# A change to a kernel

A Trainium2 kernel in raw Bass. Each change is traced through the code before it is run; then its result is given, and at the end why.

## The inputs

From the reference program:

~~~python
D_MODEL = 4096
BATCH = 1
SEQ = 256
DEPTH = 1
MLA_HEADS = 16
Q_LORA_RANK = 1024
KV_LORA_RANK = 512
QK_NOPE_DIM = 128
QK_ROPE_DIM = 64
QK_HEAD_DIM = QK_NOPE_DIM + QK_ROPE_DIM
V_HEAD_DIM = 128
MLA_WIDTH = MLA_HEADS * V_HEAD_DIM
ROPE_THETA = 10000.0
Q_BLOCK = 128
DIL_GROUPS = ((128, 1), (512, 4), (2048, 16))
N_DIL_GROUPS = 3
DSWA_HEADS_PER_GROUP = 8
DSWA_HEADS = N_DIL_GROUPS * DSWA_HEADS_PER_GROUP
DSWA_HEAD_DIM = 128
DSWA_QKV_WIDTH = DSWA_HEADS * DSWA_HEAD_DIM
DSWA_WIDTH = DSWA_HEADS_PER_GROUP * DSWA_HEAD_DIM
REL_BUCKETS = 32
REL_MAX_DISTANCE = 1024
DEEPNORM_ALPHA = (2.0 * DEPTH) ** 0.25
DEEPNORM_BETA = (8.0 * DEPTH) ** -0.25
LN_EPS = 1e-5
RMS_EPS = 1e-6
NEG_INF = -1e30
IN_SPLITS = (
    Q_LORA_RANK,
    KV_LORA_RANK + QK_ROPE_DIM,
    DSWA_QKV_WIDTH,
    DSWA_QKV_WIDTH,
    DSWA_QKV_WIDTH,
    MLA_WIDTH,
    DSWA_WIDTH,
    D_MODEL,
    D_MODEL,
)
IN_WIDTH = sum(IN_SPLITS)
DSWA_V_START = IN_OFFSETS[3]
~~~

The reference program's inputs, by name, type and shape:

~~~text
x: float32 [1, 256, 4096]
emb_ln_g: float32 [4096]
emb_ln_b: float32 [4096]
rel_bias: float32 [32, 24]
w_in: float32 [1, 4096, 22080]
q_a_norm_g: float32 [1, 1024]
w_q_b: float32 [1, 1024, 3072]
kv_a_norm_g: float32 [1, 512]
w_kv_b: float32 [1, 512, 4096]
w_o_mla: float32 [1, 2048, 4096]
w_o_dswa: float32 [1, 1024, 4096]
w_out: float32 [1, 4096, 4096]
ln_g: float32 [1, 4096]
ln_b: float32 [1, 4096]
~~~

## The kernel

This version passes the check below. Parts that the changes do not touch are left out, as marked.

~~~python
import numpy as np
from contextlib import ExitStack, contextmanager
import concourse.bass as bass
from concourse import mybir
F32 = mybir.dt.float32
F32R = mybir.dt.float32r
ALU = mybir.AluOpType
ACT = mybir.ActivationFunctionType
AX = mybir.AxisListType
P = 128
D = 4096
SEQ = 256
TT = SEQ // P
Q_RANK, KV_RANK = 1024, 512
# ... lines 15 to 27 left out
COL_DQ = COL_KVA + KV_RANK + ROPE
# ... lines 29 to 34 left out
RES, LEN = TT, P
NDR, NDL = 2 * RES - 1, 2 * LEN - 1
ROWLEN = NDR * NDL
PITCH = 768
CW = 512
RING = 4
XPARTS = D // CW
AHEAD = 3
Z_CUTS = (0, 2, 4, 8, 16, 24, 32)
WARM = 3
KT = D // P
QUAD = CW // HD
UNIT_Q = 2 * QHD
KV_PAIRS, OTHER_PAIRS, GATE_PAIRS = 6, 4, 7
PAIRS = KV_PAIRS + OTHER_PAIRS + GATE_PAIRS
QUADS = KT // 2
BLOCK_COLS = [COL_DK + CW * n for n in range(2 * KV_PAIRS)] + [COL_DQ + 4 * CW, COL_DQ + 5 * CW, COL_GD, COL_GD + CW] \
    + [COL_GM + CW, COL_GM + 2 * CW, COL_GM + 3 * CW, COL_RD + 7 * CW] \
    + [COL_RM + CW * n for n in range(8)] + [COL_RD + CW * n for n in range(1, 7)]
# ... lines 54 to 63 stand in the diff
    return (0, 2)[g] if g < 2 else (g - NQ + 1) % HIS
def hi_user_before(g):
    users = [n for n in range(max(0, g - 2 * HIS), g) if hi_buffer(n) == hi_buffer(g)]
    return users[-1] if users else None
def sevens_before(g):
    return sum(is_seven(n) for n in range(g))
def splits_before(g):
    return g + sevens_before(g)
def pair_loads(p):
    return [(0, 2, BLOCK_COLS[2 * p])] if BLOCK_COLS[2 * p + 1] == BLOCK_COLS[2 * p] + CW else \
        [(i, 1, BLOCK_COLS[2 * p + i]) for i in range(2)]
def quad_arrivals(g):
    return 16 * sum(len(pair_loads(n // QUADS)) for n in range(g % RAWS, g + 1, RAWS))
def first_sums(g):
    return 16 * sum(is_seven(n) for n in range(g % RAWS, g + 1, RAWS))
def gated_pieces(p):
    if p < KV_PAIRS + OTHER_PAIRS - 1:
        return ()
    return (1, 2) if p == KV_PAIRS + OTHER_PAIRS - 1 else (1, 2, 4)
# ... lines 83 to 93 left out
def bucket_table():
# ... lines 95 to 103 left out
    for g, (window, dil) in enumerate(GROUPS):
# ... lines 105 to 111 left out
class Section:
    def __init__(self, name, turns, chunks):
        self.name, self.turns, self.chunks = name, turns, chunks
        self.per_slot, self.per_chunk = sum(c.slots for c in chunks), len(chunks)
def sections():
# ... lines 117 to 121 left out
    half = (KV_RANK + ROPE) // 2
# ... lines 123 to 126 left out
    out = [
        Section("start", None,
                [full(COL_QA, 0, "hT")]
                + [Chunk("in", COL_KVA + half * n, 0, "h", KT // 2, 2, half, s) for n, s in ((0, "qa0"), (1, "kva0"))]
                + [full(COL_QA + CW, 0, "kva1")]),
# ... lines 132 to 144 left out
    for s in out:
        s.slot0, s.chunk0 = slot, chunk
        slot += s.per_slot * (s.turns or 1)
        chunk += s.per_chunk * (s.turns or 1)
        assert s.slot0 % RING == 0 and s.per_slot % RING == 0
        assert s.turns is None or s.per_chunk % 2 == 0
    return out, slot, chunk
SECTIONS, NSLOTS, NCHUNKS = sections()
SEC = {s.name: s for s in SECTIONS}
# ... lines 154 to 162 left out
def slots_of(section):
    n = 0
    for ci, c in enumerate(section.chunks):
        for j in range(c.slots):
            yield c, ci, j, n
            n += 1
class Steps:
    def __init__(self, engine, sem):
        self.engine, self.sem, self.n, self.i, self.per = engine, sem, 0, None, 0
    def enter(self, i, per):
        self.i, self.per, self.base = i, per, self.n
    def leave(self, turns_):
        if self.i is not None:
            assert self.n - self.base == self.per, (self.sem, self.n - self.base)
            self.n = self.base + self.per * turns_
            self.i = None
    def done(self, ins):
        ins.then_inc(self.sem, 1)
        self.n += 1
    def wait(self):
# ... lines 183 to 189 stand in the diff
ROWS = ROWS_LO + 3
def z_piece_of(k):
    return [n for n, end in enumerate(Z_CUTS[1:]) if k < end][0]
def bias_dmas(head):
    return TT if head < QUAD else 1
def bias_arrivals(head):
    return 16 * sum(bias_dmas(n) for n in range(head + 1) if n % 2 == head % 2)
def program(nc, x, emb_g, emb_b, rel_bias, w_in, qa_g, w_qb, kva_g, w_kvb, w_om, w_od, w_out, ln_g, ln_b, out):
    ident_c = nc.inline_tensor(np.eye(P, dtype=np.float32), name="identity_const").ap()
    rope_c = nc.inline_tensor(rope_table(), name="rope_const").ap()
    bucket_c = nc.inline_tensor(bucket_table(), name="bucket_const").ap()
    group_c = nc.inline_tensor(np.repeat(np.eye(NG, dtype=np.float32), GH, axis=1), name="group_const").ap()
# ... lines 202 to 207 stand in the diff
        base = (nc.sbuf_base + 31) // 32 * 32
# ... lines 209 to 218 stand in the diff
        oper_lo = sb("oper_lo", OPER + 32 * K, [P, KT, SEQ], F32R)
        w_raw = sb("w_raw", RINGS, [P, RING, 2 * CW])
        w_hi = sb("w_hi", RINGS + 16 * K, [P, RING, 2 * CW], F32R)
        w_lo = sb("w_lo", RINGS + 32 * K, [P, RING, 2 * CW], F32R)
        x_sb = sb("x_sb", R_A, [P, TT, D])
        am_hi = sb("am_hi", R_A, [P, MLA_HEADS, SEQ], F32R)
        am_lo = sb("am_lo", R_A + 16 * K, [P, MLA_HEADS, SEQ], F32R)
        resid = sb("resid", R_A, [P, TT, D])
        bucket_sb = sb("bucket_sb", R_B, [BUCKETS + NG, ROWLEN])
# ... lines 228 to 242 stand in the diff
        b_hi = sb("b_hi", R_B, [P, GH, SEQ], F32R)
        b_lo = sb("b_lo", R_B + 8 * K, [P, GH, SEQ], F32R)
        ln_g_row = sb("ln_g_row", R_B, [P, D])
        h_val = sb("h_val", R_C, [P, 4, SEQ])
        gm_sb = sb("gm_sb", R_C, [P, TT, MLA_W])
# ... lines 248 to 253 stand in the diff
        v_sb = sb("v_sb", R_C + 27 * K, [P, TT, 2, HD])
        qn_hi = sb("qn_hi", R_C + 29 * K, [P, 2, SEQ], F32R)
        a_sb = sb("a_sb", R_C, [P, TT, CW])
        dv_sb = sb("dv_sb", R_C + 4 * K, [P, TT, CW])
        dqT = sb("dqT", R_C + 8 * K, [P, QUAD, SEQ])
        dkT = sb("dkT", R_C + 12 * K, [P, QUAD, SEQ])
        o_sb = sb("o_sb", R_C + 16 * K, [P, NG, TT, QUAD, HD])
        gate_sb = sb("gate_sb", R_C + 28 * K, [P, TT, CW])
        dk_sb = sb("dk_sb", R_C + 28 * K, [P, TT, CW])
        ln_raw = sb("ln_raw", R_C, [ROWS, D])
        ln_rows_sb = sb("ln_rows_sb", R_C + 16 * K, [ROWS, D], F32R)
        o = SMALL
        ident = sb("ident", o, [P, P])
        rope_sb = sb("rope_sb", o + 512, [P, 2, TT, ROPE])
        kpeT = sb("kpeT", o + 1536, [P, SEQ], F32R)
        NV = 2 * KT + Q_RANK // P + KV_RANK // P
        gains = sb("gains", o + 2560, [P, NV])
        stat = sb("stat", o + 2880, [P, 16])
        pair = sb("pair", o + 3264, [P, TT, 2])
# ... lines 273 to 280 left out
        kva_sb = sb("kva_sb", TAIL + 1024, [P, TT, KV_RANK + ROPE])
# ... lines 282 to 293 left out
        qrope = sb("qrope", R_C + 31 * K, [P, TT, 2, ROPE])
# ... lines 295 to 298 left out
        stage = [sb(f"stage{n}", R_B + (4 + 8 * n) * K, [P, TT, CW]) for n in range(2)]
# ... lines 300 to 306 left out
        acc = [ctx.enter_context(nc.psum_tensor(f"acc{n}", [P, TT, CW], F32)) for n in range(2)]
        BK = [ctx.enter_context(nc.psum_tensor(f"bank{n}", [P, CW], F32)) for n in range(4)]
        bA, bB, bC, bD = BK
        def sem(name):
            return ctx.enter_context(nc.semaphore(name))
        w_loaded = [sem(f"w_loaded{n}") for n in range(RING)]
        w_hi_ready, w_lo_ready, slot_done, acc_free = (sem(n) for n in ("w_hi_ready", "w_lo_ready", "slot_done", "acc_free"))
        x_loaded = [sem(f"x_loaded{n}") for n in range(XPARTS)]
        consts_loaded, bias_in = sem("consts_loaded"), sem("bias_in")
        vector_step, pool_step, sqrt_ready, var_ready = (sem(n) for n in ("vector_step", "pool_step", "sqrt_ready", "var_ready"))
        gains_ps, gains_ready = sem("gains_ps"), sem("gains_ready")
        z_ready, hT_ps, hT_hi, hT_val, hT_lo = (sem(n) for n in ("z_ready", "hT_ps", "hT_hi", "hT_val", "hT_lo"))
        rows_ps, rows_ready, rows_ready2, rows_stored = (sem(n) for n in ("rows_ps", "rows_ready", "rows_ready2", "rows_stored"))
        sumsq_ready, normed, nT_ps, nT_hi, nT_val, nT_lo = (sem(n) for n in ("sumsq_ready", "normed", "nT_ps", "nT_hi", "nT_val", "nT_lo"))
        kpe_roped, kpe_ps, kpe_hi_ready, kpe_lo_ready = (sem(n) for n in ("kpe_roped", "kpe_ps", "kpe_hi_ready", "kpe_lo_ready"))
        gate_sig, gm_loaded, gm_gated = sem("gate_sig"), sem("gm_loaded"), sem("gm_gated")
        (q_evac, q_roped, qnT_ps, qpT_ps, knT_ps, qn_hi_ready, qp_hi_ready, kn_hi_ready, qk_lo_ready, scores, negmax, probs_ready,
         probsT_ps, probsT0, probsT1, o_ps, gated_ready, gT_ps, am_hi_ready, am_lo_ready) = (
            sem(n) for n in ("q_evac", "q_roped", "qnT_ps", "qpT_ps", "knT_ps", "qn_hi_ready", "qp_hi_ready", "kn_hi_ready",
                             "qk_lo_ready", "scores", "negmax", "probs_ready", "probsT_ps", "probsT0", "probsT1", "o_ps",
                             "gated_ready", "gT_ps", "am_hi_ready", "am_lo_ready"))
        (dT_ps, dTA_ready, dTB_ready, dscores, dnegmax, dprobs_ready, dprobsT_ps, dprobsT_ready, do_ps, do_ready,
         mdiff_ready, mexp_ready, mix_ready, bT_ps, b_hi_ready, b_lo_ready) = (
            sem(n) for n in ("dT_ps", "dTA_ready", "dTB_ready", "dscores", "dnegmax", "dprobs_ready", "dprobsT_ps",
                             "dprobsT_ready", "do_ps", "do_ready", "mdiff_ready", "mexp_ready", "mix_ready", "bT_ps",
                             "b_hi_ready", "b_lo_ready"))
        dk_loaded, dv_loaded, dq_loaded, gd_loaded, ym_stored = (
            sem(n) for n in ("dk_loaded", "dv_loaded", "dq_loaded", "gd_loaded", "ym_stored"))
        sig_m_loaded, ym_loaded = ([sem(f"{name}{n}") for n in range(2)] for name in ("sig_m_loaded", "ym_loaded"))
        bias_loaded = [sem(f"bias_loaded{n}") for n in range(2)]
        (r_sig, merged, mT_ps, m_hi, m_lo, h_done, ln_zeroed, ln_raw_loaded, ln_hi, ln_lo,
         last_ps, last_taken, shift_ready, shift_ps, shift_rows_ready, offsets_ps, y_done, stored) = (
            sem(n) for n in ("r_sig", "merged", "mT_ps", "m_hi", "m_lo", "h_done",
# ... lines 340 to 346 stand in the diff
            sem(n) for n in ("t_step", "t_made", "t_hi_ready", "t_lo_ready", "sum_step", "sums_ready", "q_hi_ready", "q_lo_ready",
                             "quad_done", "p1_out", "u_done", "c_done", "c_gated", "blocks_stored", "fourth_stored", "raw_free",
                             "sig_d_loaded"))
        emb_loaded, x_again, ln_g_loaded = ([sem(f"{name}{n}") for n in range(2)] for name in ("emb_loaded", "x_again", "ln_g_loaded"))
        x_rows = x[0].rearrange("(p t) d -> p t d", t=TT)
        out_rows = out[0].rearrange("(p t) d -> p t d", t=TT)
        weights = {"in": w_in[0], "qb": w_qb[0], "kvb": w_kvb[0], "om": w_om[0], "od": w_od[0], "out": w_out[0]}
        left = {"h": (oper_hi, oper_lo), "qa": (qa_hi, qa_lo), "kva": (kva_hi, kva_lo), "am": (am_hi, am_lo),
                "b": (b_hi, b_lo)}
        block = ctx.enter_context(nc.Block())
        def tok(t):
            return slice(t * P, (t + 1) * P)
        def offsets(t, n):
            return (acc[0][:, 0, :], acc[0][:, 1, :], bA[:, :], bB[:, :], bC[:, :], acc[1][:, 0, :], acc[1][:, 1, :])[(t * LAST_BLOCKS + n) % 7]
        def store(engine, t, first, n):
            cols = slice(first * CW, (first + n) * CW)
            engine.wait_ge(y_done, t * LAST_BLOCKS + first + n)
            engine.dma_start(out_rows[:, t, cols], resid[:, t, cols]).then_inc(stored, 16)
        side_banks = [b[:, :] for b in BK]
        acc_banks = [acc[n][:, t, :] for n in range(2) for t in range(TT)]
# ... lines 367 to 370 left out
        def slot_index(section, i, n):
            return at(i, section.per_slot, section.slot0 + n)
        def chunk_index(section, i, ci):
            return at(i, section.per_chunk, section.chunk0 + ci)
        def wait_slot_done(engine, section, i, n):
            engine.wait_ge(slot_done, at(i, section.per_slot, section.slot0 + n + 1))
        def wait_before_rewrite(engine, semaphore, section, i, n):
            if i is not None or section.slot0 + n >= RING:
                engine.wait_ge(semaphore, at(i, section.per_slot, section.slot0 + n - RING + 1))
        def merge_block(i, c):
            return 7 if c.side == "yd_last" else int(c.side[2:])
        def merged_tiles(i, c, j):
            return slice(4 * merge_block(i, c) + 2 * (j - 2), 4 * merge_block(i, c) + 2 * (j - 1))
        def chunk_ahead(si, n):
            s = SECTIONS[si]
            if n < s.per_slot:
                return [c for c, ci, j, m in slots_of(s) if m == n][0]
            if si + 1 == len(SECTIONS) or s.name == "start":
                return None
            c = SECTIONS[si + 1].chunks[0]
            assert s.turns is None or (c.kt, c.width) == (s.chunks[0].kt, s.chunks[0].width)
            return c
        @block.sync
        def _(sp):
            for n in range(XPARTS):
                cols = slice(n * D // XPARTS, (n + 1) * D // XPARTS)
                sp.dma_start(x_sb[:, :, cols], x_rows[:, :, cols]).then_inc(x_loaded[n], 16)
            sp.wait_ge(x_loaded[XPARTS - 4], 16)
            def quad_loads():
                for g in range(NQ):
# ... lines 401 to 410 stand in the diff
                        sp.wait_ge(raw_free, g - RAWS - (g - RAWS) // QUADS)
                    for i, n, col in pair_loads(p):
                        rows = w_in[0][2 * q * P:(2 * q + 2) * P, col:col + n * CW]
                        sp.dma_start(q_raw[g % RAWS].rearrange("p (a i) n -> p a (i n)", a=2)[:, :, i * CW:(i + n) * CW],
                                     rows.rearrange("(a p) n -> p a n", p=P)).then_inc(q_loaded[g % RAWS], 16)
                sp.wait_ge(quad_done, NQ - 2)
            for s in SECTIONS:
                if s.name == "gates":
                    quad_loads()
                with turns(nc, sp, s) as i:
                    first = [c.col if i is None else sp.snap(i * c.per + c.col) for c in s.chunks]
                    bare = [m for c, _, j, m in slots_of(s) if i is not None and j == 0 and c.col == 0]
                    for c, ci, j, n in slots_of(s):
                        if n not in bare:
                            wait_before_rewrite(sp, w_lo_ready, s, i, n + 1 if n + 1 in bare else n)
                        if s.name == "gates" and n == 3:
                            sp.wait_ge(quad_done, NQ - 1)
                        rows = weights[c.w][j * c.kt * P:(j + 1) * c.kt * P]
                        cols = rows[:, bass.ds(first[ci], c.width)]
                        ring = w_raw[:, n % RING, 0:c.kt * c.width].rearrange("p (a n) -> p a n", a=c.kt)
                        sp.dma_start(ring, cols.rearrange("(a p) n -> p a n", p=P)).then_inc(w_loaded[n % RING], 16)
            for piece in LAST_STORES[0::2]:
                store(sp, *piece)
            sp.wait_ge(stored, 16 * len(LAST_STORES))
        @block.tensor
        def _(pe):
            def product(s, i, c, ci, j, n):
                if j == 0 and (i is not None or s.chunk0 + ci >= 2):
                    pe.wait_ge(acc_free, at(i, s.per_chunk, s.chunk0 + ci - 1))
                pe.wait_ge(w_lo_ready, at(i, s.per_slot, s.slot0 + n + 1))
                hi, lo = left[c.left]
                result = acc[(s.chunk0 + ci) % 2]
# ... lines 443 to 452 left out
                ins.then_inc(slot_done, 1)
# ... lines 454 to 457 left out
            def direct_quad(p, q):
                g = p * QUADS + q
                raw_lo, hi = q_low[g % RAWS], q_hi[hi_buffer(g)]
                banks = direct_banks(p)
                pe.wait_ge(q_lo_ready, splits_before(g + 1))
                if q:
# ... lines 464 to 466 left out
                    ins.then_inc(raw_free, 1)
                    for i, t, a in parts:
                        y, k = banks[2 * i + t], 2 * q + a
                        pe.matmul(y, oper_hi[:, k, tok(t)], hi[:, 2 * a + i, :], start=False, stop=False)
                        ins = pe.matmul(y, oper_lo[:, k, tok(t)], hi[:, 2 * a + i, :], start=False, stop=q == QUADS - 1 and a == 1)
# ... lines 472 to 485 left out
            def seven_quad(p, q):
                g, n = p * QUADS + q, SEVEN.index(q)
                raw_lo, hi = q_low[g % RAWS], q_hi[hi_buffer(g)]
                sum_lo = q_sum_low[sevens_before(g) % 2]
                first, last = n == 0, n == len(SEVEN) - 1
                p2, p3, p4, x = direct_banks(p)
                p1, p6, p7, p5 = mixed_banks(p)
                if p == 0 and first:
                    pe.wait_ge(acc_free, 4)
                    pe.wait_ge(t_lo_ready, len(SEVEN))
# ... lines 496 to 499 left out
                four = ((p1, oper_hi[:, k1, tok(0)], oper_lo[:, k1, tok(0)]), (p5, t_hi[:, n, 0, :], t_lo[:, n, 0, :]),
                        (p2, oper_hi[:, k2, tok(0)], oper_lo[:, k2, tok(0)]), (p4, t_hi[:, n, 3, :], t_lo[:, n, 3, :]))
                for m, (y, b_hi_, b_lo_) in enumerate(four):
                    ins = pe.matmul(y, b_hi_, raw_lo[:, m, :], start=m < 2 and first, stop=False)
                ins.then_inc(raw_free, 1)
                for m, (y, b_hi_, b_lo_) in enumerate(four):
# ... lines 506 to 508 left out
                three(p6, t_hi[:, n, 2, :], t_lo[:, n, 2, :], hi[:, 4, :], sum_lo[:, 0, :], first, last)
                three(p7, t_hi[:, n, 1, :], t_lo[:, n, 1, :], hi[:, 5, :], sum_lo[:, 1, :], first, last)
                three(p3, oper_hi[:, k2, tok(1)], oper_lo[:, k2, tok(1)], hi[:, 6, :], sum_lo[:, 2, :], False, False).then_inc(quad_done, 1)
            def column_pairs():
                pe.wait_ge(nT_val, KV_RANK // P)
                pe.wait_ge(kpe_lo_ready, 1)
                for p in range(PAIRS):
                    for q in range(QUADS):
                        if q in SEVEN:
# ... lines 518 to 522 left out
            def last_slots(s, j0):
                for t in range(TT):
                    for j in range(j0, KT // 2):
                        if t == 0:
                            pe.wait_ge(w_lo_ready, s.slot0 + j + 1)
                        for a in range(2):
                            k, y = 2 * j + a, acc[1][:, t, :]
# ... lines 530 to 545 left out
            def first_product(j, c):
# ... lines 547 to 552 left out
                for a in range(2):
                    for t in range(TT):
                        y, k = acc[0][:, t, :], 2 * j + a
# ... lines 556 to 560 left out
                for a in range(2):
                    for t in range(TT):
                        y, k = acc[0][:, t, :], 2 * j + a
                        ins = pe.matmul(y, oper_lo[:, k, tok(t)], wh[a], start=False, stop=k == KT - 1)
                ins.then_inc(slot_done, 1)
# ... lines 566 to 582 left out
            def mla_side(step, unit1, head1, chunks):
                if step == 1:
                    pe.wait_ge(q_roped, unit1)
                    pe.wait_ge(acc_free, chunks)
# ... lines 587 to 630 left out
            def heads_T(g, i, free):
                pe.wait_ge(acc_free, free)
# ... lines 633 to 635 left out
                for n, (src, bank) in enumerate(((dk_sb, bA), (dk_sb, bB), (a_sb, bC), (a_sb, bD))):
# ... lines 637 to 675 left out
            def side(s, i, c, ci, j):
                if c.side == "qa0" and j == 2:
                    bias_rows()
                elif c.side == "kva1":
# ... lines 680 to 685 left out
                    if j == 8:
                        pe.wait_ge(kpe_roped, 1)
                        for t in range(TT):
                            ins = pe.transpose(bC[0:ROPE, tok(t)], kva_sb[:, t, KV_RANK:KV_RANK + ROPE], ident)
                        ins.then_inc(kpe_ps, 1)
                elif c.side == "qa1":
# ... lines 692 to 694 left out
                    if 6 <= j < 10:
                        norm_pair(qa_sb, j - 6, j - 4)
                elif c.side == "gm0" and j == 0:
                    pe.wait_ge(kpe_lo_ready, 1)
                elif c.side in ("mla", "mla_kv", "mla_last"):
                    step = j + 4 if c.side == "mla_kv" else j
                    unit = i if i is not None else MLA_HEADS // 2 - (1 if c.side == "mla_last" else 2)
                    mla_side(step, unit + 1, unit * 2 + 1, unit * 2 + SEC["mla"].chunk0)
# ... lines 703 to 716 left out
                        for t in range(TT):
                            f = 2 * (j - 2) + hh
                            ins = pe.transpose(BK[j - 2][:, hh * SEQ + t * P:hh * SEQ + (t + 1) * P],
                                               ym[merge_block(i, c) % 2][:, t, f * P:(f + 1) * P], ident)
                    ins.then_inc(mT_ps, 1)
            pe.wait_ge(consts_loaded, 80)
            pe.transpose(bD[:, 0:NV], vecs[:, :], ident[0:NV, 0:NV]).then_inc(gains_ps, 1)
            pe.wait_ge(x_loaded[XPARTS - 2], 16)
            for n in range(WARM):
                pe.matmul(bC[:, :], ident[:, :], ident.rearrange("p (a n) -> p a n", a=1).broadcast_to([P, CW // P, P]), start=True, stop=True)
            for s in SECTIONS:
                if s.name == "gates":
                    column_pairs()
                with turns(nc, pe, s) as i:
                    for c, ci, j, n in slots_of(s):
                        if c.side == "hT":
                            if j == 1:
                                pe.wait_ge(gains_ready, 1)
                            first_product(j, c)
# ... lines 736 to 741 stand in the diff
                            pe.wait_ge(b_lo_ready, GH // 2)
                        if s.name == "out0":
                            pe.wait_ge(m_lo, j + 1)
                        if s is SECTIONS[-1] and j >= c.slots - RING:
                            if j == c.slots - RING:
                                last_slots(s, j)
                            continue
                        product(s, i, c, ci, j, n)
                        side(s, i, c, ci, j)
            def shift_to_rows(t):
                pe.wait_ge(shift_ready, t + 1)
                pe.transpose(bD[0:ROWS, tok(t)], shift_cols[:, t, 0:ROWS], ident).then_inc(shift_ps, 1)
            def offset_block(t, n):
                e = t * LAST_BLOCKS + n
                if e == 0:
                    pe.wait_ge(ln_lo, 4)
                pe.wait_ge(shift_rows_ready, t + 1)
                if e in (5, 6):
                    pe.wait_ge(last_taken, e - 4)
# ... lines 761 to 772 left out
        def _(act):
# ... lines 774 to 778 left out
            def split_hi(s, i, c, n):
                act.wait_ge(w_loaded[n % RING], at(i, s.per_slot // RING * 16, ((s.slot0 + n) // RING + 1) * 16))
                wait_before_rewrite(act, slot_done, s, i, n)
# ... lines 782 to 800 left out
            def t_high(n):
                act.wait_ge(t_made, n + 1)
                act.activation(t_hi[:, n, :, :], t_val[:, :, :], ACT.Copy).then_inc(t_hi_ready, 1)
            def quad_high(g):
                r, h = g % RAWS, hi_buffer(g)
                if hi_user_before(g) is not None:
                    act.wait_ge(quad_done, hi_user_before(g) + 1)
                elif g:
                    act.wait_ge(w_lo_ready, SEC["start"].per_slot)
                    act.wait_ge(slot_done, SEC["start"].per_slot - 1)
                if is_seven(g):
# ... lines 812 to 814 left out
                act.activation(q_hi[h][:, 0:4, :], q_raw[r][:, :, :], ACT.Copy).then_inc(q_hi_ready, 1)
                if is_seven(g):
                    act.wait_ge(sums_ready, sevens_before(g) + 1)
                    act.activation(q_hi[h][:, 4:7, :], q_sum[sevens_before(g) % 2][:, :, :], ACT.Copy).then_inc(q_hi_ready, 1)
            def first_product_out(p):
                act.wait_ge(quad_done, p * QUADS + QUADS - 1)
# ... lines 821 to 824 left out
            def gate_pair(p):
                for n in gated_pieces(p):
                    c = {1: c_sb[3], 2: c_sb[2], 4: c_first[:, :, :]}[n]
                    act.wait_ge(c_done, 4 * p + n)
                    act.activation(c, c, ACT.Sigmoid).then_inc(c_gated, 1)
            def column_pairs():
                for g in range(NQ):
                    p, q = g // QUADS, g % QUADS
# ... lines 833 to 838 left out
                act.wait_ge(quad_done, NQ - 1)
                for n in range(AHEAD):
                    split_hi(SEC["gates"], None, SEC["gates"].chunks[0], n)
                gate_pair(PAIRS - 1)
            def norm_val(gain0, b, event):
                act.wait_ge(nT_ps, event + 1)
                for a in range(2):
                    k = 2 * b + a
                    if event >= 2:
                        act.wait_ge(nT_lo, 2 * event + a - 3)
# ... lines 849 to 875 left out
            def att(g, i, j):
                kw = SEQ if g == 0 else P
                if j == 2:
                    for n, (dst, bank) in enumerate(((dkT, bA), (dqT, bC))):
# ... lines 880 to 894 left out
            def side(s, i, c, ci, j, n):
                if (c.side, j) in T_STEPS:
                    t_high(T_STEPS.index((c.side, j)))
# ... lines 898 to 900 left out
                elif c.side == "qa0" and j == 2:
# ... lines 902 to 904 left out
                elif c.side == "kva1":
                    if j == 1:
                        act.wait_ge(acc_free, 3)
                        sums_of_squares(kva_sb, KV_RANK, 0)
# ... lines 909 to 915 left out
                elif c.side == "qa1":
                    if j == 1:
                        act.wait_ge(qa_loaded, 16)
                        sums_of_squares(qa_sb, Q_RANK, 1)
# ... lines 920 to 927 left out
                elif c.side == "gm0" and j == 0:
                    wait_slot_done(act, s, i, n - 1)
                    act.activation(gm_sb[:, :, 0:CW], acc[(s.chunk0 + ci - 1) % 2][:, :, :], ACT.Sigmoid).then_inc(gate_sig, 1)
# ... lines 931 to 950 left out
                elif c.side == "rd0" and j == 0:
                    wait_slot_done(act, s, i, n - 1)
                    act.activation(sig_d, acc[(s.chunk0 + ci - 1) % 2][:, :, :], ACT.Sigmoid).then_inc(r_sig, 1)
# ... lines 954 to 976 left out
            for si, s in enumerate(SECTIONS):
# ... lines 978 to 994 left out
        def _(dve):
            steps = Steps(dve, vector_step)
            def split_lo(s, i, c, n):
                dve.wait_ge(w_hi_ready, at(i, s.per_slot, s.slot0 + n + 1))
                wait_before_rewrite(dve, slot_done, s, i, n)
# ... lines 1000 to 1027 left out
            def evacuate(s, i, n, pieces):
# ... lines 1029 to 1031 left out
                ins.then_inc(acc_free, 1)
            def t_values(n):
                k = 2 * SEVEN[n]
# ... lines 1035 to 1037 left out
                dve.tensor_tensor(h_pair[:, :, :], oper_hi[:, k:k + 2, :].bitcast(F32), oper_lo[:, k:k + 2, :].bitcast(F32),
                                  ALU.add).then_inc(t_step, 1)
                b11, b12, b21, b22 = (h_pair[:, a, tok(t)] for a in range(2) for t in range(TT))
                t1, t3, t2, t4 = (t_val[:, m, :] for m in range(4))
# ... lines 1042 to 1049 left out
            def t_low(n):
                dve.wait_ge(t_hi_ready, n + 1)
                dve.tensor_tensor(t_lo[:, n, :, :], t_val[:, :, :], t_hi[:, n, :, :].bitcast(F32), ALU.subtract).then_inc(t_lo_ready, 1)
            def quad_sums(g):
                r, m = g % RAWS, sevens_before(g)
                raw, out_ = q_raw[r], q_sum[m % 2]
                dve.wait_ge(s1_made[r], first_sums(g))
                if m >= 2:
                    before = [n for n in range(g) if is_seven(n)][-2]
# ... lines 1059 to 1063 left out
            def quad_low(g):
                r, h = g % RAWS, hi_buffer(g)
                dve.wait_ge(q_hi_ready, splits_before(g) + 1)
                if is_seven(g):
                    dve.wait_ge(sums_ready, sevens_before(g) + 1)
                dve.tensor_tensor(q_low[r], q_raw[r], q_hi[h][:, 0:4, :].bitcast(F32), ALU.subtract).then_inc(q_lo_ready, 1)
                if is_seven(g):
# ... lines 1071 to 1073 left out
            def mixed_out(p):
                p1, p6, p7, p5 = mixed_banks(p)
                c0, c1, c2, c3 = c_sb
                dve.wait_ge(p1_out, p + 1)
                dve.tensor_tensor(c1, c0, p6, ALU.add).then_inc(u_done, 1)
                dve.wait_ge(u_done, 4 * p + 1)
                dve.tensor_tensor(c2, c1, p7, ALU.add).then_inc(u_done, 1)
                dve.wait_ge(u_done, 4 * p + 2)
                dve.tensor_tensor(c1, c1, p5, ALU.add).then_inc(u_done, 1)
                dve.tensor_tensor(c3, c2, p5, ALU.add).then_inc(u_done, 1)
            def direct_out(p):
                p2, p3, p4, x = direct_banks(p)
                c0, c1, c2, c3 = c_sb
                dve.wait_ge(quad_done, (p + 1) * QUADS)
                dve.wait_ge(u_done, 4 * (p + 1))
                dve.tensor_tensor(c3, x, c3, ALU.add).then_inc(c_done, 1)
                dve.tensor_tensor(c2, p4, c2, ALU.add).then_inc(c_done, 1)
                dve.tensor_tensor(c0, p2, c0, ALU.add).then_inc(c_done, 1)
                dve.tensor_tensor(c1, p3, c1, ALU.add).then_inc(c_done, 1)
# ... lines 1093 to 1111 stand in the diff
                direct_out(PAIRS - 1)
                split_lo(SEC["gates"], None, SEC["gates"].chunks[0], 2)
            def scale_latent(src, width, event, part):
                if part == 0:
                    dve.wait_ge(sumsq_ready, TT * event)
                    dve.tensor_scalar(stat[:, 0:2], stat[:, 4:6], 1.0 / width, RMS_EPS, ALU.mult, ALU.add).then_inc(var_ready, 1)
                elif part == 1:
                    after_root(event + 1)
                else:
                    for t in range(TT):
                        ins = dve.tensor_scalar(src[:, t, 0:width], src[:, t, 0:width], stat[:, 6 + t:7 + t], None, ALU.mult)
                    ins.then_inc(normed, 1)
            def norm_split(hi, lo, b, event):
                for a in range(2):
                    k, v = 2 * b + a, n_val[:, (2 * event + a) % 4, :]
                    dve.wait_ge(nT_val, 2 * event + a + 1)
                    dve.tensor_copy(hi[:, k, :], v).then_inc(nT_hi, 1)
                    dve.wait_ge(nT_hi, 2 * event + a + 1)
                    dve.tensor_tensor(lo[:, k, :], v, hi[:, k, :].bitcast(F32), ALU.subtract).then_inc(nT_lo, 1)
            def silu(dst, src, sigmoids):
                dve.wait_ge(gate_sig, sigmoids)
                dve.tensor_tensor(dst, dst, src, ALU.mult).then_inc(acc_free, 1)
# ... lines 1134 to 1171 left out
            def evacuate_q(s, i, n):
                wait_slot_done(dve, s, i, n - 1)
                a = acc[SEC["unit0"].chunk0 % 2][:, :, 0:UNIT_Q].rearrange("p t (h d) -> p t h d", h=2)
                unit1 = at(i, 1, {"unit0": 1, "mla": 2, "mla7": 8}[s.name])
                dve.tensor_copy(q_nope, a[:, :, :, 0:NOPE])
                dve.tensor_copy(q_rope, a[:, :, :, NOPE:QHD]).then_inc(acc_free, 1)
            def evacuate_kv(s, i, n):
                wait_slot_done(dve, s, i, n - 1)
                a = acc[(SEC["unit0"].chunk0 + 1) % 2][:, :, :].rearrange("p t (h x d) -> p t h x d", h=2, x=2)
# ... lines 1181 to 1183 left out
                ins.then_inc(acc_free, 1)
            def att(g, s, i, j):
                kw = SEQ if g == 0 else P
                if j == 2:
                    for n, (dst, bank) in enumerate(((dkT, bB), (dqT, bD))):
# ... lines 1189 to 1216 left out
            def side(s, i, c, ci, j, n):
                prev = acc[(s.chunk0 + ci - 1) % 2]
                free1 = chunk_index(s, i, ci)
                if (c.side, j) in T_STEPS:
                    t_values(T_STEPS.index((c.side, j)))
                if (c.side, j - 1) in T_STEPS:
                    t_low(T_STEPS.index((c.side, j - 1)))
# ... lines 1224 to 1228 left out
                elif c.side == "kva0":
                    half = (KV_RANK + ROPE) // 2
                    if j == 0:
                        evacuate(s, i, n, [(kva_sb[:, :, 0:half], prev[:, :, 0:half])])
                elif c.side == "kva1":
                    half = (KV_RANK + ROPE) // 2
                    if j == 0:
                        evacuate(s, i, n, [(kva_sb[:, :, half:2 * half], prev[:, :, 0:half])])
                    if j in (3, 4, 5):
                        scale_latent(kva_sb, KV_RANK, 1, j - 3)
                    if j in (6, 7):
                        norm_split(kva_hi, kva_lo, j - 6, j - 6)
# ... lines 1241 to 1244 left out
                elif c.side == "qa0":
                    if j == 0:
                        evacuate(s, i, n, [(qa_sb[:, :, 0:CW], prev[:, :, :])])
# ... lines 1248 to 1251 left out
                elif c.side == "qa1":
                    if j in (3, 4, 5):
                        scale_latent(qa_sb, Q_RANK, 2, j - 3)
# ... lines 1255 to 1291 left out
                elif c.side == "rd0" and j == 0:
                    dve.wait_ge(r_sig, 1)
                    dve.sem_inc(acc_free, 1)
                elif c.side[:2] == "yd":
                    if j == 0:
# ... lines 1297 to 1301 left out
                        dve.tensor_tensor(sig_d, prev[:, :, :], sig_d, ALU.mult).then_inc(acc_free, 1)
                        dve.wait_ge(ym_loaded[block % 2], 16 * (block // 2 + 1))
                        dve.wait_ge(acc_free, free1)
# ... lines 1305 to 1343 left out
            def residual(s, i, n, block0, prev):
                dve.wait_ge(slot_done, at(i, s.per_slot, s.slot0 + n))
                blocks = SEC["out"].per_chunk
# ... lines 1347 to 1349 left out
                dve.scalar_tensor_tensor(out=y, in0=y, scalar=ALPHA, in1=prev[:, :, :], op0=ALU.mult,
                                         op1=ALU.add).then_inc(acc_free, 1)
                dve.wait_ge(acc_free, at(i, blocks, SEC["out0"].chunk0 + block0 + 1))
# ... lines 1353 to 1361 left out
            def gated_out(s, i, n, m, prev):
                wait_slot_done(dve, s, i, n - 1)
                dve.wait_ge(sig_m_loaded[m % 2], at(i, 32, 16 * (m // 2 + 1)))
                dve.tensor_tensor(stage[m % 2], prev[:, :, :], stage[m % 2], ALU.mult).then_inc(acc_free, 1)
# ... lines 1366 to 1433 left out
            for si, s in enumerate(SECTIONS):
# ... lines 1435 to 1444 left out
            def last_stats(t):
# ... lines 1446 to 1450 left out
                dve.scalar_tensor_tensor(out=y, in0=y, scalar=ALPHA, in1=acc[1][:, t, :], op0=ALU.mult,
# ... lines 1452 to 1499 left out
        def _(pool):
# ... lines 1501 to 1525 left out
                    off = ROWLEN - 1 - ((n - t) * NDL + 2 * (LEN - 1))
                    src = bass.AP(tensor=bias_rows_d.tensor, offset=first + off, ap=[[1, P], [NDL, n], [1, P]])
                    pool.dma_start(dst, src).then_inc(bias_loaded[b], 16)
            pool.wait_ge(rows_ready, 1)
            pool.wait_ge(rows_ready2, 1)
            pool.wait_ge(bias_in, 64)
            pool.dma_start(bias_rows_d[:, 0:ROWLEN], rowsb[:, 0:ROWLEN]).then_inc(rows_stored, 16)
            pool.wait_ge(normed, 1)
            rotate(kva_sb[:, :, KV_RANK:KV_RANK + ROPE], ropet, kpe_roped, None)
            def first_sum(g):
                raw = q_raw[g % RAWS]
                pool.wait_ge(q_loaded[g % RAWS], quad_arrivals(g))
                p, q = g // QUADS, g % QUADS
                below = w_in[0][(2 * q + 1) * P:(2 * q + 2) * P, BLOCK_COLS[2 * p + 1]:BLOCK_COLS[2 * p + 1] + CW]
                pool.dma_start(raw[:, 1, :], below, accum_op=ALU.add).then_inc(s1_made[g % RAWS], 16)
            def store_pair(p):
                dst = blocks_d[2 * p:2 * p + 2].rearrange("i p t n -> p i t n")
                for n, (piece, c) in enumerate(((dst[:, 1, 1, :], c_sb[3]), (dst[:, 1, 0, :], c_sb[2]), (dst[:, 0, :, :], c_first[:, :, :]))):
                    if (1, 2, 4)[n] in gated_pieces(p):
                        pool.wait_ge(c_gated, gated_before(p) + n + 1)
# ... lines 1546 to 1562 stand in the diff
            pool.wait_ge(quad_done, NQ)
            for k in range(3):
                pool.dma_start(gm_sb[:, :, (k + 1) * CW:(k + 2) * CW], blocks_d[GM_BLOCK + k]).then_inc(gm_loaded, 16)
            pool.wait_ge(rows_stored, 16)
            shape = [P, TT, 2, ROPE]
            for n, (turns_, chunks0) in enumerate(((None, SEC["unit0"].chunk0 + 1), (6, SEC["mla"].chunk0 + 1), (None, SEC["mla7"].chunk0 + 1))):
                def one(i):
                    pool.wait_ge(acc_free, at(i, 2, chunks0))
                    rotate(q_rope, qrope, q_roped, shape)
                if turns_ is None:
                    one(None)
                else:
                    with pool.Fori(0, turns_) as i:
                        steps.enter(i, POOL_STEPS["mla"])
                        one(i)
                    steps.leave(turns_)
            pool.wait_ge(am_lo_ready, MLA_HEADS // 2)
            def load_sig_m(n):
                if n < D // CW:
                    pool.dma_start(stage[n % 2][:, :, :], blocks_d[RM_BLOCK + n]).then_inc(sig_m_loaded[n % 2], 16)
            def store_gated(n):
                pool.wait_ge(acc_free, SEC["dswa"].chunk0 + SEC["dswa"].per_chunk * (n // 4) + n % 4 + 2)
# ... lines 1585 to 1590 left out
            for u, (quad, g) in enumerate(units):
# ... lines 1592 to 1627 left out
            first = SEC["out0"].slot0
# ... lines 1629 to 1632 left out
            for n in range(D // CW):
                cols = slice(n * CW, (n + 1) * CW)
                pool.wait_ge(slot_done, first + (KT // 2) * n)
# ... lines 1636 to 1638 left out
                for row, vec in enumerate((emb_g, emb_b)):
                    pool.dma_start(emb_rows[n % 2][:, row, :], vec[cols].rearrange("(a n) -> a n", a=1).broadcast_to([P, CW])
                                   ).then_inc(emb_loaded[n % 2], 16)
                pool.wait_ge(slot_done, first + (KT // 2) * n + 3)
                pool.dma_start(ln_g_row[:, cols], ln_g[0:1, cols].broadcast_to([P, CW])).then_inc(ln_g_loaded[n % 2], 16)
                if n == 2:
                    pool.wait_ge(ln_zeroed, 1)
                    for at_ in (0, ROWS_LO):
                        pool.dma_start(ln_raw[at_:at_ + 2, :], ln_g[0:1, :].broadcast_to([2, D])).then_inc(ln_raw_loaded, 16)
                        pool.dma_start(ln_raw[at_ + 2:at_ + 3, :], ln_b[0:1, :]).then_inc(ln_raw_loaded, 16)
def kernel(x, emb_ln_g, emb_ln_b, rel_bias, w_in, q_a_norm_g, w_q_b, kv_a_norm_g, w_kv_b, w_o_mla, w_o_dswa, w_out,
# ... lines 1650 to 1657 left out
    for name, value in given.items():
        a = np.ascontiguousarray(value)
        arrays[f"in_{name}"] = a
        args.append(nc.dram_tensor(f"in_{name}", a.shape, mybir.dt.from_np(a.dtype), kind="ExternalInput").ap())
    out = nc.dram_tensor("out_h", (1, SEQ, D), F32, kind="ExternalOutput").ap()
    program(nc, *args, out)
    return run(nc, [arrays], core_ids=[0]).results[0]["out_h"]
~~~

## The check

Each version is built for the chip and then run in the instruction-level simulator with its race detector on. The run must end, and the outputs must be finite and agree with the reference within bounds. A version can fail by a data race, a semaphore race, a deadlock, NaN or inf, wrong values, a read of memory that it has not written, or a refusal by the build. The simulator fills memory that was never written with NaN and refuses most reads of bytes that still belong to an earlier tile.

## Change 1, to the kernel above

~~~diff
--- before.py
+++ after.py
@@ -54,10 +54,10 @@
 K_BLOCK, V_BLOCK, DQ_BLOCK, GD_BLOCK, GM_BLOCK, RM_BLOCK = 0, KV_PAIRS, 2 * KV_PAIRS, 2 * KV_PAIRS + 2, 2 * KV_PAIRS + 4, 2 * KV_PAIRS + 8
 RD_BLOCKS = [None] + [RM_BLOCK + 7 + n for n in range(1, 7)] + [GM_BLOCK + 3]
 QUADS = KT // 2
-SEVEN = (2, 4, 5, 7, 9, 11, 13, 14)
+SEVEN = (2, 4, 5, 6, 8, 9, 10, 12, 13, 14)
 NQ = PAIRS * QUADS
 RAWS, HIS = 6, 3
-QA_RAW = RAWS - 1
+KVA_RAW, QA_RAW = 2, RAWS - 1
 def is_seven(g):
     return g % QUADS in SEVEN
 def hi_buffer(g):
@@ -183,7 +183,7 @@
         self.engine.wait_ge(self.sem, at(self.i, self.per, self.n))
 VECTOR_STEPS = {"mla": 3, "dswa": 37, "out": 8}
 POOL_STEPS = {"mla": 2}
-T_STEPS = (("qa0", 5), ("qa0", 8), ("qa0", 11), ("qa0", 14), ("kva0", 4), ("kva0", 8), ("kva0", 12), ("kva1", 12))
+T_STEPS = (("qa0", 5), ("qa0", 8), ("qa0", 11), ("qa0", 14), ("kva0", 3), ("kva0", 6), ("kva0", 9), ("kva0", 12), ("kva1", 10), ("kva1", 13))
 LAST_BLOCKS = D // CW
 LAST_STORES = tuple((t, first, n) for t in range(TT) for first, n in ((0, 1), (1, 2), (3, 2), (5, 2), (7, 1)))
 ROWS_LO = 32
@@ -202,6 +202,7 @@
     blocks_d = nc.dram_tensor("pair_blocks", (2 * PAIRS, P, TT, CW), F32).ap()
     gated_mla_d = nc.dram_tensor("gated_mla", (D // CW, P, TT, CW), F32).ap()
     qa_d = nc.dram_tensor("latent_queries", (P, TT, Q_RANK), F32).ap()
+    kva_d = nc.dram_tensor("latent_keys", (P, 2, KV_RANK // P, SEQ), F32).ap()
     bias_rows_d = nc.dram_tensor("bias_rows", (NG * GH, PITCH), F32).ap()
     with ExitStack() as ctx:
         K = 1024
@@ -209,10 +210,9 @@
         OPER = base
         RINGS = OPER + 64 * K
         R_A = RINGS + 48 * K
-        R_B = R_A + 36 * K
+        R_B = R_A + 44 * K
         R_C = R_B + 16 * K
-        R_D = R_C + 32 * K
-        SMALL = R_D + 8 * K
+        SMALL = R_C + 32 * K
         def sb(name, at_, shape, dt=F32):
             return nc.alloc_sbuf_tensor_at(name, shape, dt, offset=at_).ap()
         oper_hi = sb("oper_hi", OPER, [P, KT, SEQ], F32R)
@@ -228,15 +228,15 @@
         rowsb = sb("rowsb", R_B + 4 * K, [NG * GH, PITCH])
         relb = sb("relb", R_B + 8 * K, [BUCKETS + NG, NG * GH])
         t_hi = sb("t_hi", R_A, [P, len(SEVEN), 4, P], F32R)
-        t_lo = sb("t_lo", R_A + 16 * K, [P, len(SEVEN), 4, P], F32R)
-        h_pair = sb("h_pair", R_A + 32 * K, [P, 2, SEQ])
-        t_val = sb("t_val", R_A + 34 * K, [P, 4, P])
-        q_raw = [sb(f"q_raw{n}", at_, [P, 4, CW]) for n, at_ in enumerate((R_B, R_B + 8 * K, RINGS + 32 * K, RINGS + 40 * K, R_D, R_C + 24 * K))]
-        q_low = [sb(f"q_low{n}", at_, [P, 4, CW], F32R) for n, at_ in enumerate((R_B, R_B + 8 * K, RINGS + 32 * K, RINGS + 40 * K, R_D, R_C + 24 * K))]
+        t_lo = sb("t_lo", R_A + 2 * len(SEVEN) * K, [P, len(SEVEN), 4, P], F32R)
+        h_pair = sb("h_pair", R_A + 4 * len(SEVEN) * K, [P, 2, SEQ])
+        t_val = sb("t_val", R_A + (4 * len(SEVEN) + 2) * K, [P, 4, P])
+        q_raw = [sb(f"q_raw{n}", at_, [P, 4, CW]) for n, at_ in enumerate((R_B, R_B + 8 * K, R_C + 16 * K, RINGS + 32 * K, RINGS + 40 * K, R_C + 24 * K))]
+        q_low = [sb(f"q_low{n}", at_, [P, 4, CW], F32R) for n, at_ in enumerate((R_B, R_B + 8 * K, R_C + 16 * K, RINGS + 32 * K, RINGS + 40 * K, R_C + 24 * K))]
         q_hi = [sb(f"q_hi{n}", at_, [P, 7, CW], F32R) for n, at_ in enumerate((R_C, RINGS, RINGS + 14 * K))]
         q_sum = [sb(f"q_sum{n}", SMALL + 3328 + n * 6 * K, [P, 3, CW]) for n in range(2)]
         q_sum_low = [sb(f"q_sum_low{n}", SMALL + 3328 + n * 6 * K, [P, 3, CW], F32R) for n in range(2)]
-        c_first = sb("c_first", R_A + 32 * K, [P, 2, CW])
+        c_first = sb("c_first", R_A + 4 * len(SEVEN) * K, [P, 2, CW])
         c_sb = [c_first[:, 0, :], c_first[:, 1, :], sb("c_third", R_C + 14 * K, [P, CW]), sb("c_fourth", RINGS + 28 * K, [P, CW])]
         qa_hi = sb("qa_hi", R_B, [P, Q_RANK // P, SEQ], F32R)
         qa_lo = sb("qa_lo", R_B + 8 * K, [P, Q_RANK // P, SEQ], F32R)
@@ -248,6 +248,7 @@
         gm_sig = sb("gm_sig", R_A, [P, 3, TT, CW])
         kva_hi = sb("kva_hi", R_C + 16 * K, [P, KV_RANK // P, SEQ], F32R)
         kva_lo = sb("kva_lo", R_C + 20 * K, [P, KV_RANK // P, SEQ], F32R)
+        kva_both = sb("kva_both", R_C + 16 * K, [P, 2, KV_RANK // P, SEQ])
         qa_sb = sb("qa_sb", R_C + 24 * K, [P, TT, Q_RANK])
         q_nope = sb("q_nope", R_C + 24 * K, [P, TT, 2, NOPE])
         q_rope = sb("q_rope", R_C + 26 * K, [P, TT, 2, ROPE])
@@ -340,7 +341,7 @@
                              "ln_zeroed", "ln_raw_loaded", "ln_hi", "ln_lo", "last_ps", "last_taken", "shift_ready", "shift_ps",
                              "shift_rows_ready", "offsets_ps", "y_done", "stored"))
         q_loaded = [sem(f"q_loaded{n}") for n in range(RAWS)]
-        qa_stored, qa_loaded = sem("qa_stored"), sem("qa_loaded")
+        qa_stored, qa_loaded, kva_stored, kva_loaded = (sem(n) for n in ("qa_stored", "qa_loaded", "kva_stored", "kva_loaded"))
         s1_made = [sem(f"s1_made{n}") for n in range(RAWS)]
         (t_step, t_made, t_hi_ready, t_lo_ready, sum_step, sums_ready, q_hi_ready, q_lo_ready, quad_done, p1_out, u_done, c_done,
          c_gated, blocks_stored, fourth_stored, raw_free, sig_d_loaded) = (
@@ -401,10 +402,12 @@
                     p, q = g // QUADS, g % QUADS
                     if g == 0:
                         sp.wait_ge(rows_stored, 16)
-                    elif g in (2, 3):
-                        sp.wait_ge(slot_done, SEC["start"].per_slot - (2 if g == 2 else 0))
+                    elif g == KVA_RAW:
+                        sp.wait_ge(kva_stored, 16)
+                    elif g in (3, 4):
+                        sp.wait_ge(slot_done, SEC["start"].per_slot - (2 if g == 3 else 0))
                     elif g == QA_RAW:
-                        sp.wait_ge(qa_stored, 16)
+                        sp.wait_ge(qa_stored, 32)
                     elif g >= RAWS and (g - RAWS) % QUADS == 0:
                         sp.wait_ge(quad_done, g - RAWS + 1)
                     elif g >= RAWS:
@@ -736,6 +739,7 @@
                             continue
                         if s.name == "unit0" and j == 0:
                             pe.wait_ge(nT_lo, (Q_RANK + KV_RANK) // P)
+                            pe.wait_ge(kva_loaded, 16)
                         if c.left == "am" and j == 0:
                             pe.wait_ge(am_lo_ready, MLA_HEADS // 2)
                         if c.left == "b" and j == 0:
@@ -1093,19 +1097,19 @@
             def column_pairs():
                 for g in range(NQ):
                     p, q = g // QUADS, g % QUADS
-                    sums_late = p > 0 and q == SEVEN[0] + 1
+                    sums_late = q == SEVEN[0] + 1 if p else q == 1
                     if g + 1 < NQ and is_seven(g + 1) and not sums_late:
                         quad_sums(g + 1)
                     if p and q == 2:
                         direct_out(p - 1)
                     quad_low(g)
-                    if sums_late:
+                    if g == 1:
+                        dve.wait_ge(slot_done, SEC["start"].per_slot)
+                        dve.tensor_copy(qa_sb[:, :, CW:2 * CW], acc[1][:, :, :]).then_inc(acc_free, 1)
+                    if sums_late and is_seven(g + 1):
                         quad_sums(g + 1)
                     if p and q == 0:
                         mixed_out(p - 1)
-                    if g == 1:
-                        dve.wait_ge(slot_done, SEC["start"].per_slot)
-                        dve.tensor_copy(qa_sb[:, :, CW:2 * CW], acc[1][:, :, :]).then_inc(acc_free, 1)
                 mixed_out(PAIRS - 1)
                 for n in range(2):
                     split_lo(SEC["gates"], None, SEC["gates"].chunks[0], n)
@@ -1546,17 +1550,25 @@
                     else:
                         pool.wait_ge(c_done, 4 * p + (1, 2, 4)[n])
                     pool.dma_start(piece, c).then_inc(blocks_stored if n else fourth_stored, 16)
+            pool.wait_ge(acc_free, 1)
+            pool.dma_start(qa_d[:, :, 0:CW], qa_sb[:, :, 0:CW]).then_inc(qa_stored, 16)
+            pool.wait_ge(nT_lo, KV_RANK // P)
+            pool.dma_start(kva_d[:, :, :, :], kva_both[:, :, :, :]).then_inc(kva_stored, 16)
             for g in range(NQ):
                 if is_seven(g):
                     first_sum(g)
                 if g == SEVEN[0]:
                     pool.wait_ge(acc_free, 4)
-                    pool.dma_start(qa_d[:, :, :], qa_sb[:, :, :]).then_inc(qa_stored, 16)
+                    pool.dma_start(qa_d[:, :, CW:2 * CW], qa_sb[:, :, CW:2 * CW]).then_inc(qa_stored, 16)
                 if g >= QUADS and g % QUADS == SEVEN[4]:
                     store_pair(g // QUADS - 1)
-            last_user = NQ - 1 - (NQ - 1 - QA_RAW) % RAWS
-            pool.wait_ge(raw_free, last_user - last_user // QUADS)
-            pool.dma_start(qa_sb[:, :, :], qa_d[:, :, :]).then_inc(qa_loaded, 16)
+            for buffer in (KVA_RAW, QA_RAW):
+                last_user = NQ - 1 - (NQ - 1 - buffer) % RAWS
+                pool.wait_ge(raw_free, last_user - last_user // QUADS)
+                if buffer == QA_RAW:
+                    pool.dma_start(qa_sb[:, :, :], qa_d[:, :, :]).then_inc(qa_loaded, 16)
+                else:
+                    pool.dma_start(kva_both[:, :, :, :], kva_d[:, :, :, :]).then_inc(kva_loaded, 16)
             store_pair(PAIRS - 1)
             pool.wait_ge(fourth_stored, 16 * PAIRS)
             pool.wait_ge(blocks_stored, 32 * PAIRS)
~~~

### Trace

1. The diff by hunk.
- `SEVEN` grows from 8 to 10 entries; `KVA_RAW = 2` is new, `QA_RAW` stays 5.
- `T_STEPS` grows to 10 pairs.
- `kva_d` is a new DRAM tensor.
- `R_B` moves up 8K and `R_D` goes.
- `t_lo`, `h_pair`, `t_val` and `c_first` move with `len(SEVEN)`. Raw buffer 2 sits at `R_C + 16 * K`; ring buffers become 3 and 4.
- `kva_both` aliases `kva_hi` and `kva_lo`.
- Semaphores `kva_stored` and `kva_loaded` are new.
- SP load waits change for g = 2 to 5.
- PE waits on `kva_loaded` in `unit0`.
- DVE `column_pairs` reorders `quad_sums(2)` and the qa copy.
- Pool splits the qa store, stores kva and reloads both.

2. Space. `t_hi` is 10·4·128·4 = 20K at R_A, and `t_lo` fills 20K to 40K. `h_pair` is 2K at 40K and `t_val` 2K at 42K, ending at 44K = `R_B`. `c_first` is 4K at 40K. `SMALL` was R_A+36+16+32+8 = R_A+92K and is now R_A+44+16+32 = R_A+92K, so the total is unchanged. The printed R_C tensors end by 32K: `qrope` at 31K is 1K, `gate_sb` at 28K is 4K. Some allocation lines are left out; whether one names `R_D` cannot be seen.

3. Does `c_first` land on live T data? It covers `h_pair` and `t_val` only, as before. `first_product_out(0)` waits `quad_done` 15, behind PE's `t_lo_ready` wait for all 10, so the scratch is dead by then.

4. T schedule. The last step, ("kva1", 13), has its `t_low` at j = 14, inside 16 slots. Every pair of steps is at least 3 apart, so `t_low(n)` precedes `t_values(n+1)`, and it waits `t_hi_ready` n+1, which covers ACT's read of `t_val`. Index n reaches 9, within the tensors. Could the T test swallow another kva1 action at j = 10 or 13? On DVE the two T tests are separate `if`s, but the lines joining them to the `elif` chain, and ACT's lines 898 to 900, are left out. This stays a residual doubt.

5. Are the kva bytes complete when stored? Pool waits `nT_lo` 4. `norm_split` runs at j = 6 and 7 with two k each: four increments. Each `lo` subtraction waits `nT_hi` for its own copy, so the fourth increment covers all hi and lo. `kva_both` is [P, 2, 4, 256] F32, 8K; its first 4K is `kva_hi` and its second `kva_lo`. Source and destination are both F32, so the DMA does not cast.

6. Overwriting kva: SP at g = 2 runs `sp.wait_ge(kva_stored, 16)` before loading buffer 2. The store is issued before Pool's quad loop, and nothing earlier on Pool depends on quads. This closes.

7. Ring buffers. Buffer 3 is at RINGS+32K, `w_lo` slots 0 and 1 at 4K each; start has 64 slots, so their last users are 60 and 61 and `slot_done` 62 frees them. g = 3 waits 64-2 = 62. g = 4 waits 64 for slots 2 and 3. Correct.

8. The qa store. The first half waits `acc_free` 1, raised by the qa0 evacuation of columns 0:CW. The second half waits `acc_free` 4, after the DVE copy into CW:2CW, disjoint from the half in flight. Two DMAs share `qa_stored`; the Trainium skill's page on DMA warns that partial counts say nothing, but g = 5 waits the full 32.

9. Is there a cycle at the beginning? DVE g = 0: `quad_low(0)`. At g = 1, `sums_late` is true: `quad_low(1)`, copy (`acc_free` 4), then `quad_sums(2)`. That needs Pool `first_sum(2)`, needing SP load 2, needing `kva_stored`. Pool then waits `acc_free` 4, already raised independently of it. SP load 5 follows. PE's first seven quad at q = 2 waits `acc_free` 4 too. No cycle. At g = 3, `sums_late` is false, so `quad_sums(4)` runs early, needing only loads 3 and 4.

10. Is every seven quad summed once? For p = 0, g = 2 comes late at q = 1, the rest early. For p > 0, q = 4 comes late at q = 3, and `is_seven(g + 1)` holds; q = 2 comes early at q = 1. At q = 15 the next q is 0, not seven. Each once.

11. `q_sum` has two buffers with three sevens in a row. `quad_sums(14)` runs in DVE iteration 13 and needs quad 12 done (the entry [-2]); quad 12's lows were issued in iteration 12. Likewise 10 needs 8 and 6 needs 4. No cycle.

12. PSUM groups: sevens still begin at q = 2 and end at 14, so `start` on the first and the `quad_done` p·16+15 wait for mixed banks hold. Quads 0, 1 and 15 stay direct.

13. `store_pair` now stands at q = 8 rather than 9. It needs `c_done` of p-1, issued at DVE q = 2, whose earlier sums Pool already started. For gated pairs it needs ACT's `gate_pair`, whose iteration is left out. If ACT gates after `quad_high(9)`, Pool's `first_sum(9)` would be stuck behind it; the printed lines cannot decide this.

14. End of the quads. Last users: 271 uses buffer 1, 270 uses 0, 269 uses 5, 268 uses 4, 267 uses 3, 266 uses 2. `raw_free` gains one per quad except q = 0, so after quad g it is g - g//16. For KVA: 269 % 6 = 5, giving 266 and 266-16 = 250. For QA: 269-16 = 253. Quad 266 is q = 10, a seven quad; its increment is on the last raw reader, and PE matmuls complete in order. The reload therefore follows all uses, and the kva_d write precedes it through SP load 2.

15. `w_lo` rewrite: slots 0 and 1 hold quad 267's lows and are split after `mixed_out(16)`, which waits `p1_out` 17, hence `quad_done` 271. Slot 2 holds quad 268's and follows `direct_out`'s wait for 272. Closed.

16. Reading kva again: PE in `unit0` runs `pe.wait_ge(kva_loaded, 16)` at each j == 0. Between reload and read, printed writers touch R_C 0 to 16K (`gm_sb`) and 24K up (`qa_sb`). The hi and lo bits return unchanged, so the F32R views hold the same rounded values.

17. Numerics: ten quads rather than eight take the seven-product form, with the same three-term split; the error should rise only slightly.

18. Weighing: no printed line shows a fault. The riskiest new access is the quad load over `kva_hi` at g = 2, closed by `sp.wait_ge(kva_stored, 16)` together with `pool.wait_ge(nT_lo, KV_RANK // P)`; its return is closed by the `kva_loaded` wait. What remains is in left-out lines: the gate iteration and the T-step chain, where a deadlock would be the likeliest failure. The forecast is a pass.

Verdict before the run: it passes the check (chance of passing: 85 in 100).

### Result

The version read memory that it had not written, or went out of bounds.

~~~text
RuntimeError: Attempt to read data for sbuf tensor kva_both_97 (id: 54) accessed memory that's potentially conflicting with
  - kva_hi_95 (line 217, 
~~~

## Trying a fix

The message refuses a read through `kva_both` because its bytes may conflict with `kva_hi`; the rest of the list is cut off. `norm_split(kva_hi, kva_lo, ...)` writes the 8K at `R_C + 16 * K` under two tensors, and the new Pool store reads it under a third, allocated by the added `kva_both` line. Waiting `nT_lo` 4 orders the events but does not make `kva_both` the tensor that was written. The reload has the same slip reversed: it writes `kva_both`, and the PE in `unit0` reads `kva_hi` and `kva_lo`. A repair must give writer, store, reload and matmul one tensor. Making both halves slices of one F32R `kva_both` mends both ends without extra copies or semaphores. The store views it as F32; the Pool reload keeps an F32R destination, where a cast is allowed.

~~~diff
--- before.py
+++ after.py
@@ -247,7 +247,6 @@
         gm_sb = sb("gm_sb", R_C, [P, TT, MLA_W])
         gm_sig = sb("gm_sig", R_A, [P, 3, TT, CW])
-        kva_hi = sb("kva_hi", R_C + 16 * K, [P, KV_RANK // P, SEQ], F32R)
-        kva_lo = sb("kva_lo", R_C + 20 * K, [P, KV_RANK // P, SEQ], F32R)
-        kva_both = sb("kva_both", R_C + 16 * K, [P, 2, KV_RANK // P, SEQ])
+        kva_both = sb("kva_both", R_C + 16 * K, [P, 2, KV_RANK // P, SEQ], F32R)
+        kva_hi, kva_lo = kva_both[:, 0, :, :], kva_both[:, 1, :, :]
         qa_sb = sb("qa_sb", R_C + 24 * K, [P, TT, Q_RANK])
         q_nope = sb("q_nope", R_C + 24 * K, [P, TT, 2, NOPE])
@@ -1554,5 +1553,5 @@
             pool.dma_start(qa_d[:, :, 0:CW], qa_sb[:, :, 0:CW]).then_inc(qa_stored, 16)
             pool.wait_ge(nT_lo, KV_RANK // P)
-            pool.dma_start(kva_d[:, :, :, :], kva_both[:, :, :, :]).then_inc(kva_stored, 16)
+            pool.dma_start(kva_d[:, :, :, :], kva_both[:, :, :, :].bitcast(F32)).then_inc(kva_stored, 16)
             for g in range(NQ):
                 if is_seven(g):
~~~

Every printed access to the latent keys now goes through one tensor at the same addresses, so neither the store nor the later matmuls read bytes under a foreign name. Space and semaphore counts stay as they were. The new risk is the reload from F32 into F32R: it should leave the already rounded values unchanged, but the build must accept the cast. The gate iteration and the T-step chain, partly left out, could still hide a second fault. A pass is the likelier outcome. Chance of passing: 77 in 100.

The patched version passed the check.

The run confirms that one `kva_both`, written and read in slices, passes with the F32 view of the store and the F32R destination of the reload; the patched version was not run on a chip. The store moves the same bytes behind the same waits, so for the reported read the patch only satisfies the checker's ownership rule. Nothing of the change is given up. The failing run stopped at the store, so the reload's need for mending is not proven alone. The sentence that a repair must give all four accesses one tensor was too strong: separate stores and reloads of `kva_hi` and `kva_lo`, each under its own name, would also keep every read under the name that wrote the bytes.

## Why change 1 failed

The deciding rule comes from the check's text, which refuses a read of bytes that still belong to an earlier tile, and from the message. Before the change the printed lines write and read the halves only as `kva_hi` and `kva_lo`.

For the reported read only the checker objects: the address and layout are the same, and the store waits `nT_lo` 4, raised by the last subtraction, after its wait on `nT_hi`. A chip run of the failing version: not run.

The trace in hindsight. Step 5 stopped short. Its facts on completeness, address and dtype hold, but it closed on them. It assumed that equal addresses make a legal read, without asking who writes under the name `kva_both` before the store. In the failing version its only printed writer is the reload, long after the first read. The allocation line and the check's sentence on an earlier tile's bytes were enough.

Step 16 left the same question open at the reload: that the bits "return unchanged" does not answer ownership. Step 18's "no printed line shows a fault" was therefore false: the printed allocation and store show it.

Step 11 stands: quads 6, 10 and 14 need quads 4, 8 and 12, each the second-last seven before it, and the runs of three sevens are 4 to 6, 8 to 10 and 12 to 14.

The doubts of steps 4 and 13 did not come true: the patched version leaves those lines alone and passed.

To carry over. When a change adds an SBUF tensor at the address of existing ones, list for that new name the writer before its first read; in this simulator the same address under another name is not enough, while a `bitcast` of the written tensor passed.
